# A change to a kernel

A Trainium2 kernel in raw Bass. Each change is traced through the code before it is run; then its result is given, and at the end why.

## The inputs

From the reference program:

~~~python
D_MODEL = 1024
BATCH = 1
SEQ = 2048
DEPTH = 1
EPS = 1e-6
N_BRANCHES = 3
D_SSM = 3 * D_MODEL // 4
SSM_GROUP = 16
SSM_GROUPS = D_SSM // SSM_GROUP
SSM_STATE = 64
DT_MIN = 0.001
DT_MAX = 0.1
ATTN_HEAD_DIM = 64
ATTN_HEADS_PER_GROUP = 4
ATTN_CONFIGS = ((128, 1), (512, 4), (2048, 16))
N_ATTN_HEADS = ATTN_HEADS_PER_GROUP * len(ATTN_CONFIGS)
D_ATTN = N_ATTN_HEADS * ATTN_HEAD_DIM
ATTN_BLOCK = 128
NUM_BUCKETS = 32
REL_MAX_DISTANCE = 2048
NEG_INF = -1e30
MEM_LEN = 256
MEM_HEADS = 4
MEM_HEAD_DIM = D_MODEL // 8
D_MEM = MEM_HEADS * MEM_HEAD_DIM
D_IN = 2 * D_SSM + 4 * D_ATTN + 2 * D_MEM + N_BRANCHES * D_MODEL
kernel_name = "hybrid_s5_dilated_attn_memxattn_gated"
_drawn_inputs = setup_inputs
def setup_inputs(seed: int = 0) -> dict:
    key = jax.random.key(seed)
    ks = jax.random.split(key, 32)
    f32 = jnp.float32
    def nrm(k, shape, scale):
        return jax.random.normal(k, shape, f32) * scale
    G, P, Hg = SSM_GROUPS, SSM_STATE, SSM_GROUP
    return {
        "x": nrm(ks[0], (BATCH, SEQ, D_MODEL), 1.0),
        "mem": nrm(ks[1], (BATCH, MEM_LEN, D_MODEL), 1.0),
        "norm_g": 1.0 + nrm(ks[2], (DEPTH, D_MODEL), 0.1),
        "mem_norm_g": 1.0 + nrm(ks[3], (DEPTH, D_MODEL), 0.1),
        "w_in": nrm(ks[4], (DEPTH, D_MODEL, D_IN), D_MODEL ** -0.5),
        "b_gate": nrm(ks[5], (DEPTH, N_BRANCHES * D_MODEL), 0.1),
        "ssm_lambda_re": -0.5 + nrm(ks[6], (DEPTH, G, P), 0.01),
        "ssm_lambda_im": math.pi * jnp.arange(P, dtype=f32) + nrm(ks[7], (DEPTH, G, P), 0.01),
        "ssm_log_dt": jax.random.uniform(ks[8], (DEPTH, G), f32, math.log(DT_MIN), math.log(DT_MAX)),
        "ssm_b_re": nrm(ks[9], (DEPTH, G, P, Hg), (0.5 / Hg) ** 0.5),
        "ssm_b_im": nrm(ks[10], (DEPTH, G, P, Hg), (0.5 / Hg) ** 0.5),
        "ssm_c_re": nrm(ks[11], (DEPTH, G, Hg, P), (0.5 / P) ** 0.5),
        "ssm_c_im": nrm(ks[12], (DEPTH, G, Hg, P), (0.5 / P) ** 0.5),
        "ssm_d": nrm(ks[13], (DEPTH, D_SSM), 0.5),
        "w_glu": nrm(ks[14], (DEPTH, D_SSM, D_SSM), D_SSM ** -0.5),
        "b_glu": nrm(ks[15], (DEPTH, D_SSM), 0.1),
        "w_mem_kv": nrm(ks[16], (DEPTH, D_MODEL, 2 * D_MEM), D_MODEL ** -0.5),
        "w_br_ssm": nrm(ks[17], (DEPTH, D_SSM, D_MODEL), D_SSM ** -0.5),
        "w_br_attn": nrm(ks[18], (DEPTH, D_ATTN, D_MODEL), D_ATTN ** -0.5),
        "w_br_mem": nrm(ks[19], (DEPTH, D_MEM, D_MODEL), D_MEM ** -0.5),
        "w_out": nrm(ks[20], (DEPTH, D_MODEL, D_MODEL), D_MODEL ** -0.5),
        "rel_bias": nrm(ks[21], (NUM_BUCKETS, N_ATTN_HEADS), 0.5),
        "final_norm_g": 1.0 + nrm(ks[22], (D_MODEL,), 0.1),
    }
def setup_inputs(seed=0):
    import zlib
    import numpy as np
    out = dict(_drawn_inputs(seed))
    spreads = {}
    factors = {'norm_g': 5.285,
     'mem_norm_g': 8.0,
     'b_gate': 8.0,
     'ssm_lambda_re': 64.0,
     'ssm_lambda_im': 64.0,
     'ssm_log_dt': 64.0,
     'ssm_b_re': 64.0,
     'ssm_b_im': 64.0,
     'ssm_c_re': 64.0,
     'ssm_c_im': 64.0,
     'w_glu': 6.651,
     'b_glu': 35.72,
     'rel_bias': 5.809}
    for name, (base, spread) in spreads.items():
        noise = np.random.default_rng([zlib.crc32(name.encode()), seed]).standard_normal(out[name].shape)
        drawn = base * np.exp(spread * noise) if base else spread * noise
        out[name] = jnp.asarray(drawn.astype(out[name].dtype))
    for name, factor in factors.items():
        out[name] = (out[name] * factor).astype(out[name].dtype)
    return out
~~~

## The kernel

This version passes the check below. Parts that the changes do not touch are left out, as marked.

~~~python
import math
from contextlib import ExitStack
import numpy as np
import concourse.bass as bass
from concourse import mybir
F32 = mybir.dt.float32
F32R = mybir.dt.float32r
ACT = mybir.ActivationFunctionType
ALU = mybir.AluOpType
AX = mybir.AxisListType
P = 128
D = 1024
L = 2048
KD = D // P
CW = 512
NQ = L // CW
EPS = 1e-6
D_SSM, HG, NS = 768, 16, 64
G = D_SSM // HG
GB = P // HG
# ... lines 21 to 23 left out
CH = P // HG
NC = L // CH
HD, HPG = 64, 4
DIL = (1, 4, 16)
NH = HPG * len(DIL)
NBLK = L // P
KS = D_SSM // P
MH, MD, ML = 4, 128, 256
NBUCKET, MAXD = 32, 2048
BIG = 1e30
T_U, T_ZS, T_Q, T_K, T_V, T_ZA, T_QM, T_ZM, T_G = 0, 6, 12, 18, 24, 30, 36, 40, 44
NT = 68
# ... lines 36 to 39 left out
def build_program(nc, x_t, mem_t, norm_g, mem_norm_g, final_g, w_in, w_kv, b_gate, ssm_par, ssm_d, w_glu, b_glu,
                  w_br, w_out, rel_bias, buckets, ident_c, anti_c, sign_c, steps_c, powers_c, y_out):
    ctx = ExitStack()
    with ctx:
        def sb(stack, name, shape, dt=F32):
            return stack.enter_context(nc.sbuf_tensor(name, shape, dt))
        def sem(name):
            return ctx.enter_context(nc.semaphore(name))
        def dram(name, shape):
            return nc.dram_tensor(name, shape, F32).ap()
        proj_d = dram("proj_d", [NT, P, L])
        v_d = dram("v_d", [3, P, 2 * L])
        ys_d = dram("ys_d", [KS, P, L])
        o_d = dram("o_d", [16, P, L])
        mats_d = dram("mats_d", [NU, P, UG, 5, P])
        cs_d = dram("cs_d", [NU, P, UG, 2, NC])
# ... lines 56 to 59 left out
        psum = [ctx.enter_context(nc.psum_tensor(f"bank{i}", [P, 512], F32)) for i in range(8)]
        w_raw = sb(ctx, "w_raw", [P, 2, KD, P])
        w_hi = sb(ctx, "w_hi", [P, 2, KD, P], F32R)
        w_lo = sb(ctx, "w_lo", [P, 2, KD, P], F32R)
# ... lines 64 to 66 left out
        g_in = sb(ctx, "g_in", [P, 3, KD])
        bg = sb(ctx, "bg", [P, 24])
        bglu = sb(ctx, "bglu", [P, KS])
# ... lines 70 to 73 left out
        w_split = [sem(f"w_split{s}") for s in range(2)]
        w_hi_done = sem("w_hi_done")
        consts = sem("consts")
        const_loaded = sem("const_loaded")
        block_ends = sem("block_ends")
        def load_pair(sp, n, src0, src1, kt=KD):
            for s, src in enumerate((src0, src1)):
# ... lines 81 to 101 stand in the diff
        NKV = 4
        x_loaded = [sem(f"x_loaded{i}") for i in range(2)]
        sq_ready, sq_used, root_done, rstd_done = (sem(s) for s in (
# ... lines 105 to 120 left out
        N_MAIN = m
# ... lines 122 to 132 left out
        def unit_of(m, ahead=0):
            u, part = divmod(m - M_TAB + ahead, 2)
            return (u, part) if 0 <= u < NU else (None, part)
        with ExitStack() as ph:
            h_hi = sb(ph, "h_hi", [P, KD, L], F32R)
            h_lo = sb(ph, "h_lo", [P, KD, L], F32R)
            ev = sb(ph, "ev", [P, 2, L])
            with ExitStack() as pn:
                xa = sb(pn, "xa", [P, KD, CW])
                sq = sb(pn, "sq", [P, 4, CW])
                rstd = sb(pn, "rstd", [P, 2, CW])
# ... lines 144 to 170 left out
            with nc.Block() as block:
                @block.sync
                def _(sp):
# ... lines 174 to 180 left out
                    for j, (w, src, cols, _, _) in enumerate(jobs):
                        if j >= 2:
                            sp.wait_ge(h_ready, 2 * (j - 1))
                        sp.dma_start(xbuf[j % 2][:, :, 0:w], src[:, :, cols]).then_inc(x_loaded[j % 2], 16)
                        if j < NKV:
                            load_pair(sp, j, w_kv[2 * j], w_kv[2 * j + 1])
                    pairs = [(tiles(i, 0), tiles(i, 1)) for _, _, n, tiles, _ in segments for i in range(n)]
# ... lines 188 to 497 left out
                def _(pe):
                    pe.wait_ge(consts, 2)
                    def sum_squares(j):
# ... lines 501 to 503 left out
                        for k in range(KD):
                            pe.wait_ge(sq_ready, 8 * j + k + 1)
                            mm = nc.tensor.matmul(psum[2 + j % 2][:, 0:w], ones[:, :], sq[:, k % 4, 0:w],
                                                  start=(k == 0), stop=(k == KD - 1)).then_inc(sq_used, 1)
                    def memory_kv(n):
                        for s in range(2):
                            pe.wait_ge(w_split[s], n + 1)
                        mcol = L - CW
                        for s in range(2):
                            if n < 2:
                                pairs = [(wt(s, k), (h_hi[:, k, mcol:mcol + ML], h_lo[:, k, mcol:mcol + ML]))
                                         for k in range(KD)]
                                out = psum[4 + n][:, ML * s:ML * (s + 1)]
                            else:
                                tok = slice(mcol + P * s, mcol + P * (s + 1))
                                pairs = [((h_hi[:, k, tok], h_lo[:, k, tok]), (w_hi[:, :, k, :], w_lo[:, :, k, :]))
                                         for k in range(KD)]
                                out = psum[4 + n][:, ML * s:ML * (s + 1)].rearrange("p (a b) -> p a b", a=2)
                            three_pass(out, pairs).then_inc(kv_mm, 1)
                    def table_window(m, s):
# ... lines 524 to 526 left out
                        if u is not None and part == 1:
                            pe.wait_ge(ca_ready, u + 1)
                            pe.wait_ge(bank_free, 8 * m)
                            for g in range(UG):
                                mm = nc.tensor.matmul(psum[7][0:HG, P * g:P * (g + 1)], bb[:, g, :],
                                                      ca[:, g, 0:CH, :], start=True, stop=True)
                            mm.then_inc(k_mm, 1)
                        u, part = unit_of(m, -2)
                        if u is not None and part == 0:
                            pe.wait_ge(ba_ready, u + 1)
                            pe.wait_ge(bank_free, 8 * m)
                            for half, b in ((0, ba), (1, bas)):
                                for g in range(UG):
                                    mm = nc.tensor.transpose(psum[6 + half][:, P * g:P * (g + 1)],
                                                             b[:, g, :, :].rearrange("p s h -> p (s h)"), ident[:, :])
                                mm.then_inc(bt_mm, 1)
# ... lines 543 to 559 left out
                    for kind, m0, n, tiles, r in segments:
                        for i in range(n):
                            m = m0 + i
                            for s in range(2):
                                table_window(m, s)
                                pe.wait_ge(w_split[s], NKV + m + 1)
                                if kind == "value":
                                    pe.wait_ge(w_split[1], NKV + m + 1)
                                for c in range(NQ):
# ... lines 569 to 579 left out
                                    if kind != "value":
                                        cols = slice(CW * c, CW * (c + 1))
                                        mm = three_pass(bank[:, :], [(wt(s, k), (h_hi[:, k, cols], h_lo[:, k, cols]))
                                                                     for k in range(KD)])
                                        mm.then_inc(mm_done, 1)
                                        continue
                                    for half in range(2):
                                        b = 2 * (4 * s + c) + half
                                        res, blk = divmod(b, NBLK // r)
                                        first = res + r * P * blk
                                        tok = slice(first, first + r * (P - 1) + 1, r)
                                        out = bank[:, 256 * half:256 * (half + 1)].rearrange(
                                            "p (a b) -> p a b", a=2)
                                        mm = three_pass(out, [((h_hi[:, k, tok], h_lo[:, k, tok]),
                                                               (w_hi[:, :, k, :], w_lo[:, :, k, :]))
                                                              for k in range(KD)])
                                    mm.then_inc(mm_done, 1)
        mats_loaded = [sem(f"mats_loaded{i}") for i in range(2)]
        v_mm, turned, w_sum, scanned, state_done, y_mm, y_out_done = (sem(a) for a in (
            "v_mm", "turned", "w_sum", "scanned", "state_done", "y_mm", "y_out_done"))
        ys_stored = [sem(f"ys_stored{i}") for i in range(2)]
        BLOADS = 2 * 3 + CH
        with ExitStack() as ph:
            mats = sb(ph, "mats", [P, 2, GB, 5, P])
            csb = sb(ph, "csb", [P, 2, GB, 2, NC])
# ... lines 605 to 615 stand in the diff
                    for b in range(NB):
                        i = b % 2
                        if b >= 2:
                            sp.wait_ge(y_mm, GB * (b - 1))
                        for part in range(2):
                            gs = slice(UG * part, UG * (part + 1))
                            sp.dma_start(mats[:, i, gs, :, :], mats_d[2 * b + part]).then_inc(mats_loaded[i], 16)
                            sp.dma_start(csb[:, i, gs, :, :], cs_d[2 * b + part]).then_inc(mats_loaded[i], 16)
                            sp.dma_start(m8b[:, i, gs], m8_d[2 * b + part]).then_inc(mats_loaded[i], 16)
                        src = proj_d[T_U + b].rearrange("(g h) (s c) -> s h g c", g=GB, s=CH)
                        for t in range(CH):
# ... lines 627 to 650 stand in the diff
                                dve.wait_ge(mats_loaded[b % 2], 16 * BLOADS * (b // 2 + 1))
                            dve.wait_ge(v_mm, q + 1)
# ... lines 653 to 671 stand in the diff
                            if g == 0:
                                pe.wait_ge(mats_loaded[b % 2], 16 * BLOADS * (b // 2 + 1))
# ... lines 674 to 680 stand in the diff
                        if q >= LAG:
                            q2 = q - LAG
# ... lines 683 to 689 stand in the diff
                            for part in range(2):
                                mm = nc.tensor.matmul(y[:, 1:NC], mats[:, b % 2, g, 2 + part, :],
                                                      xz[:, q2 % R, part, 0:NC - 1], start=False, stop=(part == 1))
                            mm.then_inc(y_mm, 1)
                @block.scalar
                def _(act):
                    for b in range(NB):
                        for g in range(GB):
                            q = GB * b + g
# ... lines 699 to 705 stand in the diff
                        for t in range(CH):
                            act.dma_start(dst[t], yb[HG * t:HG * (t + 1), b % 2, :, :]).then_inc(ys_stored[b % 2], 16)
                    for i in range(2):
# ... lines 709 to 725 left out
        with ExitStack() as ph:
            oT = sb(ph, "oT", [P, NH // 2, L])
            qk = sb(ph, "qk", [P, 2, 2, L])
            with ExitStack() as pa:
# ... lines 730 to 743 left out
                with nc.Block() as block:
                    @block.sync
                    def _(sp):
# ... lines 747 to 749 left out
                        for pair in range(2):
                            for a, t in enumerate((T_Q, T_K)):
                                sp.dma_start(qk[:, pair, a, :], proj_d[t + pair]).then_inc(qk_loaded[pair], 16)
# ... lines 753 to 757 left out
                        for h in range(NH):
                            row = bias_d[h // HPG, h]
                            src = bass.AP(row.tensor, row.offset, [[1, P], [1, 256]])
                            sp.dma_start(mirrored[:, h, :], src).then_inc(bias_loaded, 16)
                        sp.wait_ge(bias_turned, NH // 2)
                        sp.dma_start(vg[:, 1, :, :].rearrange("p b c -> p (b c)"), v_d[1]).then_inc(vg_loaded[1], 16)
                        for pair in range(2, NH // 2):
                            n = sum(1 for b in batches if b[0] < 2 * (pair - 1))
                            sp.wait_ge(s_mm, n)
                            for a, t in enumerate((T_Q, T_K)):
                                sp.dma_start(qk[:, pair % 2, a, :], proj_d[t + pair]).then_inc(
# ... lines 769 to 785 left out
                    def _(pe):
# ... lines 787 to 796 left out
                        def scores(t):
                            h, g, blocks, nk = batches[t]
                            pair, half = divmod(h, 2)
                            rows = slice(64 * half, 64 * half + 64)
                            pe.wait_ge(qk_loaded[pair % 2], 32 * (pair // 2 + 1))
# ... lines 802 to 1024 left out
        with ExitStack() as ph:
# ... lines 1026 to 1034 left out
            with nc.Block() as block:
# ... lines 1036 to 1044 left out
                def _(pool):
                    for h in range(MH):
                        pool.wait_ge(mo_out, MB * (h + 1))
                        pool.dma_start(o_d[12 + h], zm[:, h % 2, :]).then_inc(om_kept[h % 2], 16)
# ... lines 1049 to 1051 left out
                def _(pe):
                    def scores(t):
# ... lines 1054 to 1057 left out
                        for i in range(2):
                            q = qm[:, h % 2, P * (2 * b + i):P * (2 * b + i + 1)]
                            mm = nc.tensor.matmul(psum[t % 2][:, ML * i:ML * (i + 1)], q, k_mem[:, h, :],
                                                  start=True, stop=True)
                        mm.then_inc(ms_mm, 1)
                    def turn(t):
# ... lines 1064 to 1066 left out
                        for kb in range(2):
                            for i in range(2):
                                mm = nc.tensor.transpose(psum[2 + t % 2][:, P * (2 * kb + i):P * (2 * kb + i + 1)],
                                                         em[:, t % 4, i, P * kb:P * (kb + 1)], ident[:, :])
                        mm.then_inc(mt_mm, 1)
                    def output(t):
# ... lines 1073 to 1076 left out
                        for kb in range(2):
                            mm = nc.tensor.matmul(psum[4 + t % 2][:, 0:2 * P], v_mem[:, kb, MD * h:MD * (h + 1)],
                                                  pt[:, t % 3, kb, :], start=(kb == 0), stop=(kb == 1))
                        mm.then_inc(mo_mm, 1)
# ... lines 1081 to 1088 left out
                def _(dve):
# ... lines 1090 to 1105 left out
                    def gate(t):
                        h, b = divmod(t, MB)
# ... lines 1108 to 1119 left out
                def _(act):
# ... lines 1121 to 1128 left out
                    def keep_turned(t):
# ... lines 1130 to 1132 left out
                        nc.scalar.activation(pt[:, t % 3, :, :].rearrange("p a b -> p (a b)"), psum[2 + t % 2][:, :],
                                             ACT.Copy).then_inc(mt_out, 1)
                    for t in range(NT_M + 2):
                        if t < NT_M:
# ... lines 1137 to 1143 stand in the diff
        os_kept = [sem(f"os_kept{i}") for i in range(2)]
        N_GLU = NKV + N_MAIN
# ... lines 1146 to 1166 stand in the diff
                        pool.dma_start(zs[:, n, :], proj_d[T_ZS + n]).then_inc(zs_loaded[n], 16)
                    for n in range(KS):
                        i = n % 2
                        pool.wait_ge(g_z, NQ * (n + 1))
                        pool.dma_start(o_d[n], zs[:, i, :]).then_inc(os_kept[i], 16)
                        if n + 2 < KS:
                            pool.wait_ge(os_kept[i], 16 * (n // 2 + 1))
                            pool.dma_start(zs[:, i, :], proj_d[T_ZS + n + 2]).then_inc(zs_loaded[i], 16)
                    for i in range(2):
# ... lines 1176 to 1184 stand in the diff
                            act.wait_ge(g_mm, u + 1)
                            if u >= 2:
                                act.wait_ge(g_y, u - 1)
                            nc.scalar.activation(sg[:, u % 2, :], psum[4 * (n % 2) + c][:, :], ACT.Sigmoid,
                                                 bias=bglu[:, n:n + 1]).then_inc(g_sig, 1)
# ... lines 1190 to 1207 stand in the diff
                                    :, CW // NC * c:CW // NC * (c + 1), :]
                                nc.vector.tensor_tensor(z, y.rearrange("p (s c) -> p s c", c=NC), z,
                                                        ALU.mult).then_inc(g_z, 1)
                            if pair < 2:
                                split_pair(dve, N_GLU + pair + 1, lambda s: (g_mm, 8 * pair + 4 * s + 4), KS,
# ... lines 1213 to 1225 stand in the diff
                                for k in range(KS)]).then_inc(g_mm, 1)
        NBR, NOUT = D // P, D // (2 * P)
        N_MRG = N_GLU + 3
        o_loaded, o_hi_done, o_split = sem("o_loaded"), sem("o_hi_done"), sem("o_split")
# ... lines 1230 to 1232 left out
        b_mm, b_gated, b_sum, m_hi_done, m_split = (sem(a) for a in (
            "b_mm", "b_gated", "b_sum", "m_hi_done", "m_split"))
        p_mm, y_sum, y_sq, y_acc, f_mm, f_root, f_rstd, y_out_ready = (sem(a) for a in (
# ... lines 1236 to 1242 stand in the diff
            m_hi = sb(ph, "m_hi", [P, KD, CW], F32R)
            m_lo = sb(ph, "m_lo", [P, KD, CW], F32R)
            xq = sb(ph, "xq", [P, KD, CW])
            tb = sb(ph, "tb", [P, CW])
            sqb = sb(ph, "sqb", [P, CW])
# ... lines 1248 to 1272 stand in the diff
                def _(pool):
                    for q in range(NQ):
                        for n in range(NBR):
                            u = NBR * q + n
                            if u >= 2:
                                pool.wait_ge(b_sum, u - 1)
                            src = proj_d[T_G:NT].rearrange("(b n) p c -> n p b c", b=3)
                            pool.dma_start(gt[:, u % 2, :, :], src[n][:, :, chunk_cols(q)]).then_inc(
                                gt_loaded[u % 2], 16)
                            if n == 2 and q:
                                pool.wait_ge(y_out_ready, KD * q)
                                pool.dma_start(y_out[:, :, chunk_cols(q - 1)], xq[:, :, :]).then_inc(y_kept, 16)
                    pool.wait_ge(y_out_ready, KD * NQ)
                    pool.dma_start(y_out[:, :, chunk_cols(NQ - 1)], xq[:, :, :]).then_inc(y_kept, 16)
                    pool.wait_ge(y_kept, 16 * NQ)
                @block.tensor
                def _(pe):
                    def total(q):
                        pe.wait_ge(y_acc, KD * (q + 1))
                        nc.tensor.matmul(psum[7][:, :], ones[:, :], acc[:, :], start=True, stop=True).then_inc(f_mm, 1)
                    for q in range(NQ):
                        for n in range(NBR):
                            u = NBR * q + n
                            for s in range(2):
                                pe.wait_ge(w_split[s], N_MRG + 12 * q + n + 1)
                            if n == 0:
                                pe.wait_ge(o_split, 4 * (q + 1))
                            for b, (k0, k1) in enumerate(BR):
# ... lines 1301 to 1330 stand in the diff
                                             scale=1.0 / D).then_inc(f_root, 1)
                    for piece in range(4):
                        split_hi(0, piece)
                    for q in range(NQ):
                        for n in range(NBR):
                            u = NBR * q + n
                            act.wait_ge(b_sum, u + 1)
                            if n == 0 and q:
                                act.wait_ge(p_mm, KD * q)
                            nc.scalar.activation(m_hi[:, n, :], tb[:, :], ACT.Copy).then_inc(m_hi_done, 1)
                            if n == 0 and q:
                                root(q - 1)
                        for n in range(KD):
                            u = KD * q + n
# ... lines 1345 to 1348 left out
                            if n % 2 and q + 1 < NQ:
                                split_hi(q + 1, n // 2)
                    root(NQ - 1)
                @block.vector
                def _(dve):
# ... lines 1354 to 1360 stand in the diff
                        nc.vector.reciprocal(rs[:, :], rs[:, :]).then_inc(f_rstd, 1)
                        dve.wait_ge(f_rstd, q + 1)
# ... lines 1363 to 1380 stand in the diff
                            dve.wait_ge(gt_loaded[u % 2], 16 * (u // 2 + 1))
                            gates = gt[:, u % 2, :, :]
                            for b in range(3):
# ... lines 1384 to 1390 stand in the diff
                            dve.wait_ge(b_half, u + 1)
                            if u:
                                dve.wait_ge(m_split, u)
                            nc.vector.tensor_tensor(tb[:, :], gates[:, 0, :], gates[:, 2, :],
                                                    ALU.add).then_inc(b_sum, 1)
                            dve.wait_ge(m_hi_done, u + 1)
                            nc.vector.tensor_tensor(m_lo[:, n, :], tb[:, :], m_hi[:, n, :].bitcast(F32),
                                                    ALU.subtract).then_inc(m_split, 1)
# ... lines 1399 to 1401 left out
                        for n in range(KD):
                            u = KD * q + n
# ... lines 1404 to 1415 stand in the diff
                                    dve.wait_ge(f_mm, q)
                                nc.vector.tensor_copy(acc[:, :], sqb[:, :]).then_inc(y_acc, 1)
                            else:
                                dve.wait_ge(y_acc, u)
                                nc.vector.tensor_tensor(acc[:, :], acc[:, :], sqb[:, :], ALU.add).then_inc(y_acc, 1)
                            if n % 2 and q + 1 < NQ:
                                split_lo(q + 1, n // 2)
                    normalise(NQ - 1)
# ... lines 1424 to 1475 left out
        "w_glu": tiles(i["w_glu"][0]), "b_glu": by_channel(i["b_glu"][0]),
# ... lines 1477 to 1494 left out
~~~

## The check

Each version is built for the chip and then run in the instruction-level simulator with its race detector on. The run must end, and the outputs must be finite and agree with the reference within bounds. A version can fail by a data race, a semaphore race, a deadlock, NaN or inf, wrong values, a read of memory that it has not written, or a refusal by the build. The simulator fills memory that was never written with NaN and refuses most reads of bytes that still belong to an earlier tile.

## Change 1, to the kernel above

~~~diff
--- before.py
+++ after.py
@@ -81,21 +81,21 @@
                 if not (isinstance(n, int) and n == 0):
                     sp.wait_ge(w_split[s], n)
                 sp.dma_start(w_raw[:, s, 0:kt, :], src).then_inc(w_loaded[s], 16)
-        def split_pair(dve, n, used, kt=KD, slots=(0, 1)):
+        def split_pair(dve, n, used, kt=KD, slots=(0, 1), into=(w_hi, w_lo)):
             for s in slots:
                 dve.wait_ge(w_loaded[s], 16 * (n + 1))
                 if used is not None:
                     dve.wait_ge(*used(s))
-                nc.vector.tensor_copy(w_hi[:, s, 0:kt, :], w_raw[:, s, 0:kt, :]).then_inc(w_hi_done, 1)
+                hi, lo = (t[:, s, 0:kt, :] for t in into)
+                nc.vector.tensor_copy(hi, w_raw[:, s, 0:kt, :]).then_inc(w_hi_done, 1)
                 dve.wait_ge(w_hi_done, 2 * n + s + 1)
-                nc.vector.tensor_tensor(w_lo[:, s, 0:kt, :], w_raw[:, s, 0:kt, :],
-                                        w_hi[:, s, 0:kt, :].bitcast(F32), ALU.subtract).then_inc(w_split[s], 1)
-        def three_pass(out, pairs):
+                nc.vector.tensor_tensor(lo, w_raw[:, s, 0:kt, :], hi.bitcast(F32), ALU.subtract).then_inc(w_split[s], 1)
+        def three_pass(out, pairs, start=True, stop=True):
             last = None
             for n, ((ah, al), (bh, bl)) in enumerate(pairs):
-                nc.tensor.matmul(out, ah, bh, start=(n == 0), stop=False)
+                nc.tensor.matmul(out, ah, bh, start=(start and n == 0), stop=False)
                 nc.tensor.matmul(out, ah, bl, start=False, stop=False)
-                last = nc.tensor.matmul(out, al, bh, start=False, stop=(n == len(pairs) - 1))
+                last = nc.tensor.matmul(out, al, bh, start=False, stop=(stop and n == len(pairs) - 1))
             return last
         def wt(s, k, cols=slice(0, P)):
             return w_hi[:, s, k, cols], w_lo[:, s, k, cols]
@@ -605,11 +605,11 @@
             m8b = sb(ph, "m8b", [P, 2, GB])
             ub = sb(ph, "ub", [P, 2, GB, NC])
             yb = sb(ph, "yb", [P, 2, GB, NC])
-            tv = sb(ph, "tv", [P, 3, 2, NC])
-            wv = sb(ph, "wv", [P, 3, NC])
-            zv = sb(ph, "zv", [P, 3, NC])
-            xz = sb(ph, "xz", [P, 3, 2, NC])
-            R = 3
+            tv = sb(ph, "tv", [P, 4, 2, NC])
+            wv = sb(ph, "wv", [P, 4, NC])
+            zv = sb(ph, "zv", [P, 4, NC])
+            xz = sb(ph, "xz", [P, 4, 2, NC])
+            R = 4
             with nc.Block() as block:
                 @block.sync
                 def _(sp):
@@ -627,24 +627,15 @@
                             sp.dma_start(ub[HG * t:HG * (t + 1), i, :, :], src[t]).then_inc(mats_loaded[i], 16)
                 @block.gpsimd
                 def _(pool):
-                    for q in range(G + 1):
-                        if q < G:
-                            pool.wait_ge(turned, q + 1)
-                            if q >= R:
-                                pool.wait_ge(scanned, q - R + 1)
-                            nc.gpsimd.tensor_tensor(wv[:, q % R, :], tv[:, q % R, 0, :], tv[:, q % R, 1, :],
-                                                    ALU.add).then_inc(w_sum, 1)
-                        if q >= 1:
-                            g = q - 1
-                            pool.wait_ge(scanned, g + 1)
-                            if g >= R:
-                                pool.wait_ge(y_mm, g - R + 1)
-                            z = zv[:, g % R, :].unsqueeze(1).to_broadcast((P, 2, NC))
-                            nc.gpsimd.tensor_tensor(xz[:, g % R, :, :], csb[:, g // GB % 2, g % GB, :, :], z,
-                                                    ALU.mult).then_inc(state_done, 1)
+                    for q in range(G):
+                        pool.wait_ge(turned, q + 1)
+                        if q >= R:
+                            pool.wait_ge(scanned, q - R + 1)
+                        nc.gpsimd.tensor_tensor(wv[:, q % R, :], tv[:, q % R, 0, :], tv[:, q % R, 1, :],
+                                                ALU.add).then_inc(w_sum, 1)
                 @block.vector
                 def _(dve):
-                    for q in range(G + 1):
+                    for q in range(G + 2):
                         if q < G:
                             if q % GB == 0:
                                 b = q // GB
@@ -653,19 +644,25 @@
                             if q >= R:
                                 dve.wait_ge(w_sum, q - R + 1)
                             nc.vector.tensor_tensor(tv[:, q % R, :, :],
-                                                    psum[q % R][:, :].rearrange("p (a c) -> p a c", a=2),
+                                                    psum[q % 4][:, :].rearrange("p (a c) -> p a c", a=2),
                                                     csb[:, q // GB % 2, q % GB, :, :], ALU.mult).then_inc(turned, 1)
-                        if q >= 1:
-                            g = q - 1
+                        if q >= 2:
+                            g = q - 2
                             dve.wait_ge(w_sum, g + 1)
                             if g >= R:
                                 dve.wait_ge(state_done, g - R + 1)
                             m = m8b[:, g // GB % 2, g % GB:g % GB + 1].to_broadcast((P, NC))
                             nc.vector.tensor_tensor_scan(zv[:, g % R, :], m, wv[:, g % R, :], 0.0,
                                                          ALU.mult, ALU.add).then_inc(scanned, 1)
+                            dve.wait_ge(scanned, g + 1)
+                            if g >= R:
+                                dve.wait_ge(y_mm, g - R + 1)
+                            z = zv[:, g % R, :].unsqueeze(1).to_broadcast((P, 2, NC))
+                            nc.vector.tensor_tensor(xz[:, g % R, :, :], csb[:, g // GB % 2, g % GB, :, :], z,
+                                                    ALU.mult).then_inc(state_done, 1)
                 @block.tensor
                 def _(pe):
-                    LAG = 2
+                    LAG = 3
                     for q in range(G + LAG):
                         if q < G:
                             b, g = divmod(q, GB)
@@ -674,7 +671,7 @@
                             if q >= R:
                                 pe.wait_ge(turned, q - R + 1)
                             for half in range(2):
-                                mm = nc.tensor.matmul(psum[q % R][:, NC * half:NC * (half + 1)],
+                                mm = nc.tensor.matmul(psum[q % 4][:, NC * half:NC * (half + 1)],
                                                       mats[:, b % 2, g, half, :], ub[:, b % 2, g, :],
                                                       start=True, stop=True)
                             mm.then_inc(v_mm, 1)
@@ -683,7 +680,7 @@
                             b, g = divmod(q2, GB)
                             if q2 >= R:
                                 pe.wait_ge(y_out_done, q2 - R + 1)
-                            y = psum[3 + q2 % R]
+                            y = psum[4 + q2 % 4]
                             nc.tensor.matmul(y[:, 0:NC], mats[:, b % 2, g, 4, :], ub[:, b % 2, g, :],
                                              start=True, stop=False)
                             pe.wait_ge(state_done, q2 + 1)
@@ -699,7 +696,7 @@
                             act.wait_ge(y_mm, q + 1)
                             if g == 0 and b >= 2:
                                 act.wait_ge(ys_stored[b % 2], 16 * CH * (b // 2))
-                            nc.scalar.activation(yb[:, b % 2, g, :], psum[3 + q % R][:, 0:NC],
+                            nc.scalar.activation(yb[:, b % 2, g, :], psum[4 + q % 4][:, 0:NC],
                                                  ACT.Gelu_apprx_tanh).then_inc(y_out_done, 1)
                         act.wait_ge(y_out_done, GB * (b + 1))
                         dst = ys_d[b].rearrange("(g h) (s c) -> s h g c", g=GB, s=CH)
@@ -1137,7 +1134,7 @@
                             exponentials(t)
                         if t >= 2:
                             keep_turned(t - 2)
-        yr_loaded = [sem(f"yr_loaded{i}") for i in range(2)]
+        yr_loaded = [sem(f"yr_loaded{c}") for c in range(NQ)]
         ys_hi_done, ys_split = sem("ys_hi_done"), sem("ys_split")
         g_mm, g_sig, g_y, g_z = sem("g_mm"), sem("g_sig"), sem("g_y"), sem("g_z")
         zs_loaded = [sem(f"zs_loaded{i}") for i in range(2)]
@@ -1146,21 +1143,20 @@
         with ExitStack() as ph:
             ys_hi = sb(ph, "ys_hi", [P, KS, L], F32R)
             ys_lo = sb(ph, "ys_lo", [P, KS, L], F32R)
-            yr = sb(ph, "yr", [P, 2, L])
+            yr = sb(ph, "yr", [P, KS, L])
             sg = sb(ph, "sg", [P, 2, CW])
             zs = sb(ph, "zs", [P, 2, L])
             with nc.Block() as block:
                 @block.sync
                 def _(sp):
-                    for i in range(2 * KS):
-                        if i in (0, 1, KS + 2):
-                            pair = min(i, 2)
-                            load_pair(sp, N_GLU + pair, w_glu[2 * pair], w_glu[2 * pair + 1], KS)
-                        if 2 <= i < 2 + KS:
-                            sp.wait_ge(ys_split, i - 1)
-                        elif i >= 2:
-                            sp.wait_ge(g_z, NQ * (i - 1 - KS))
-                        sp.dma_start(yr[:, i % 2, :], ys_d[i % KS]).then_inc(yr_loaded[i % 2], 16)
+                    for c in range(NQ):
+                        cols = slice(CW * c, CW * (c + 1))
+                        sp.dma_start(yr[:, :, cols], ys_d[:, :, cols].rearrange("k p c -> p k c")).then_inc(
+                            yr_loaded[c], 16)
+                        if c == 0:
+                            load_pair(sp, N_GLU, w_glu[0], w_glu[1], KS)
+                    for pair in (1, 2):
+                        load_pair(sp, N_GLU + pair, w_glu[2 * pair], w_glu[2 * pair + 1], KS)
                 @block.gpsimd
                 def _(pool):
                     for n in range(2):
@@ -1176,9 +1172,10 @@
                         pool.wait_ge(os_kept[i], 16 * KS // 2)
                 @block.scalar
                 def _(act):
-                    for k in range(KS):
-                        act.wait_ge(yr_loaded[k % 2], 16 * (k // 2 + 1))
-                        nc.scalar.activation(ys_hi[:, k, :], yr[:, k % 2, :], ACT.Copy).then_inc(ys_hi_done, 1)
+                    for c in range(NQ):
+                        act.wait_ge(yr_loaded[c], 16)
+                        cols = slice(CW * c, CW * (c + 1))
+                        nc.scalar.activation(ys_hi[:, :, cols], yr[:, :, cols], ACT.Copy).then_inc(ys_hi_done, 1)
                     for n in range(KS):
                         for c in range(NQ):
                             u = NQ * n + c
@@ -1190,18 +1187,18 @@
                 @block.vector
                 def _(dve):
                     split_pair(dve, N_GLU, lambda s: (mm_done, 8 * N_MAIN), KS)
-                    for k in range(KS):
-                        dve.wait_ge(ys_hi_done, k + 1)
-                        nc.vector.tensor_tensor(ys_lo[:, k, :], yr[:, k % 2, :], ys_hi[:, k, :].bitcast(F32),
+                    for c in range(NQ):
+                        dve.wait_ge(ys_hi_done, c + 1)
+                        cols = slice(CW * c, CW * (c + 1))
+                        nc.vector.tensor_tensor(ys_lo[:, :, cols], yr[:, :, cols], ys_hi[:, :, cols].bitcast(F32),
                                                 ALU.subtract).then_inc(ys_split, 1)
                     for pair in range(3):
                         for n in (2 * pair, 2 * pair + 1):
-                            dve.wait_ge(yr_loaded[n % 2], 16 * ((KS + n) // 2 + 1))
                             dve.wait_ge(zs_loaded[n % 2], 16 * (n // 2 + 1))
                             for c in range(NQ):
                                 u = NQ * n + c
                                 dve.wait_ge(g_sig, u + 1)
-                                y = yr[:, n % 2, CW * c:CW * (c + 1)]
+                                y = yr[:, n, CW * c:CW * (c + 1)]
                                 nc.vector.tensor_tensor(y, sg[:, u % 2, :], y, ALU.mult).then_inc(g_y, 1)
                                 dve.wait_ge(g_y, u + 1)
                                 z = zs[:, n % 2, :].rearrange("p (c s) -> p s c", s=CH)[
@@ -1213,13 +1210,14 @@
                                            (n % 2,))
                 @block.tensor
                 def _(pe):
-                    pe.wait_ge(ys_split, KS)
                     for n in range(KS):
                         s = n % 2
                         pe.wait_ge(w_split[s], N_GLU + n // 2 + 1)
                         for c in range(NQ):
                             if n >= 2:
                                 pe.wait_ge(g_sig, NQ * (n - 2) + c + 1)
+                            if n == 0:
+                                pe.wait_ge(ys_split, c + 1)
                             cols = slice(CW * c, CW * (c + 1))
                             three_pass(psum[4 * s + c][:, :], [
                                 (wt(s, k), (ys_hi[:, k, cols], ys_lo[:, k, cols]))
@@ -1236,7 +1234,9 @@
             "p_mm", "y_sum", "y_sq", "y_acc", "f_mm", "f_root", "f_rstd", "y_out_ready"))
         with ExitStack() as ph:
             KO = 16
-            orw = sb(ph, "orw", [P, KO, CW])
+            orw = sb(ph, "orw", [P, KO // 2, CW])
+            wx_hi = sb(ph, "wx_hi", [P, 2, KD, P], F32R)
+            wx_lo = sb(ph, "wx_lo", [P, 2, KD, P], F32R)
             o_hi = sb(ph, "o_hi", [P, KO, CW], F32R)
             o_lo = sb(ph, "o_lo", [P, KO, CW], F32R)
             gt = sb(ph, "gt", [P, 2, 3, CW])
@@ -1248,25 +1248,32 @@
             acc = sb(ph, "acc", [P, CW])
             rs = sb(ph, "rs", [P, CW])
             BR = ((0, 6), (6, 12), (12, 16))
+            def wq(i, s, k):
+                hi, lo = (w_hi, w_lo) if i % 2 == 0 else (wx_hi, wx_lo)
+                return hi[:, s, k, :], lo[:, s, k, :]
             def chunk_cols(q):
                 return slice(CW * q, CW * (q + 1))
             with nc.Block() as block:
                 @block.sync
                 def _(sp):
+                    def load_o(q, half):
+                        if q or half:
+                            sp.wait_ge(o_split, 4 * q + 2 * half)
+                        src = o_d[KO // 2 * half:KO // 2 * (half + 1), :, chunk_cols(q)]
+                        sp.dma_start(orw[:, :, :], src.rearrange("k p c -> p k c")).then_inc(o_loaded, 16)
                     for q in range(NQ):
                         if q == 0:
-                            sp.dma_start(orw[:, :, :], o_d[:, :, chunk_cols(0)].rearrange(
-                                "k p c -> p k c")).then_inc(o_loaded, 16)
+                            load_o(0, 0)
                         for i in range(NBR):
                             load_pair(sp, N_MRG + 12 * q + i, w_br[i, 0], w_br[i, 1])
+                            if i == 0:
+                                load_o(q, 1)
                             if i == 1:
                                 if q:
                                     sp.wait_ge(y_kept, 16 * q)
                                 sp.dma_start(xq[:, :, :], x_t[:, :, chunk_cols(q)]).then_inc(xq_loaded, 16)
                             if i == 4 and q + 1 < NQ:
-                                sp.wait_ge(o_split, 4 * (q + 1))
-                                sp.dma_start(orw[:, :, :], o_d[:, :, chunk_cols(q + 1)].rearrange(
-                                    "k p c -> p k c")).then_inc(o_loaded, 16)
+                                load_o(q + 1, 0)
                         for i in range(NOUT):
                             load_pair(sp, N_MRG + 12 * q + NBR + i, w_out[2 * i], w_out[2 * i + 1])
                 @block.gpsimd
@@ -1301,30 +1308,35 @@
                                 if u >= 2:
                                     pe.wait_ge(b_gated, 3 * (u - 2) + b + 1)
                                 three_pass(psum[3 * (n % 2) + b][:, :], [
-                                    (wt(k // 8, k % 8), (o_hi[:, k, :], o_lo[:, k, :]))
+                                    (wq(n, k // 8, k % 8), (o_hi[:, k, :], o_lo[:, k, :]))
                                     for k in range(k0, k1)]).then_inc(b_mm, 1)
                             if n == 0 and q:
                                 total(q - 1)
                         for n in range(KD):
                             pe.wait_ge(w_split[n % 2], N_MRG + 12 * q + NBR + n // 2 + 1)
                             if n == 0:
-                                pe.wait_ge(m_split, KD * (q + 1))
+                                pe.wait_ge(m_split, KD * (q + 1) - 1)
                             if n < 2 and q:
                                 pe.wait_ge(y_sum, KD * q)
                                 pe.wait_ge(f_root, q)
                             if n >= 2:
                                 pe.wait_ge(y_sum, KD * q + n - 1)
-                            three_pass(psum[6 + n % 2][:, :], [
-                                (wt(n % 2, k), (m_hi[:, k, :], m_lo[:, k, :])) for k in range(KD)]).then_inc(p_mm, 1)
+                            out = psum[6 + n % 2][:, :]
+                            parts = [(wq(NBR + n // 2, n % 2, k), (m_hi[:, k, :], m_lo[:, k, :])) for k in range(KD)]
+                            three_pass(out, parts[:-1], stop=False)
+                            if n == 0:
+                                pe.wait_ge(m_split, KD * (q + 1))
+                            three_pass(out, parts[-1:], start=False).then_inc(p_mm, 1)
                     total(NQ - 1)
                 @block.scalar
                 def _(act):
                     def split_hi(q, piece):
-                        act.wait_ge(o_loaded, 16 * (q + 1))
+                        act.wait_ge(o_loaded, 16 * (2 * q + piece // 2 + 1))
                         if q:
                             act.wait_ge(b_mm, 3 * NBR * q)
                         ks = slice(4 * piece, 4 * piece + 4)
-                        nc.scalar.activation(o_hi[:, ks, :], orw[:, ks, :], ACT.Copy).then_inc(o_hi_done, 1)
+                        rows = slice(4 * (piece % 2), 4 * (piece % 2) + 4)
+                        nc.scalar.activation(o_hi[:, ks, :], orw[:, rows, :], ACT.Copy).then_inc(o_hi_done, 1)
                     def root(q):
                         act.wait_ge(f_mm, q + 1)
                         nc.scalar.activation(rs[:, :], psum[7][:, :], ACT.Sqrt, bias=eps[:, 0:1],
@@ -1354,7 +1366,8 @@
                     def split_lo(q, piece):
                         dve.wait_ge(o_hi_done, 4 * q + piece + 1)
                         ks = slice(4 * piece, 4 * piece + 4)
-                        nc.vector.tensor_tensor(o_lo[:, ks, :], orw[:, ks, :], o_hi[:, ks, :].bitcast(F32),
+                        rows = slice(4 * (piece % 2), 4 * (piece % 2) + 4)
+                        nc.vector.tensor_tensor(o_lo[:, ks, :], orw[:, rows, :], o_hi[:, ks, :].bitcast(F32),
                                                 ALU.subtract).then_inc(o_split, 1)
                     def normalise(q):
                         dve.wait_ge(f_root, q + 1)
@@ -1363,18 +1376,22 @@
                         for n in range(KD):
                             nc.vector.scalar_tensor_tensor(xq[:, n, :], xq[:, n, :], g_in[:, 2, n:n + 1], rs[:, :],
                                                            ALU.mult, ALU.mult).then_inc(y_out_ready, 1)
-                    def used(q, i):
-                        if q == 0 and i == 0:
-                            return lambda s: (g_mm, 4 * KS)
-                        if i == 0:
-                            return lambda s: (p_mm, KD * q - 1 + s)
-                        if i <= NBR:
-                            return lambda s: (b_mm, 3 * (NBR * q + i - 1) + 2 + s)
-                        return lambda s: (p_mm, KD * q + 2 * (i - NBR - 1) + 1 + s)
+                    def split_next(i):
+                        if i >= 12 * NQ:
+                            return
+                        q, n = divmod(i - 2, 12)
+                        if i < 2:
+                            used = (lambda s: (g_mm, 4 * KS)) if i == 0 else None
+                        elif n < NBR:
+                            used = lambda s: (b_mm, 3 * (NBR * q + n) + 2 + s)
+                        else:
+                            used = lambda s: (p_mm, KD * q + 2 * (n - NBR) + 1 + s)
+                        split_pair(dve, N_MRG + i, used, into=(w_hi, w_lo) if i % 2 == 0 else (wx_hi, wx_lo))
+                    split_next(0)
                     for piece in range(4):
-                        if piece == 0:
-                            split_pair(dve, N_MRG, used(0, 0))
                         split_lo(0, piece)
+                        if piece == 1:
+                            split_next(1)
                     for q in range(NQ):
                         for n in range(NBR):
                             u = NBR * q + n
@@ -1384,7 +1401,7 @@
                                 dve.wait_ge(b_mm, 3 * u + b + 1)
                                 nc.vector.tensor_tensor(gates[:, b, :], psum[3 * (n % 2) + b][:, :], gates[:, b, :],
                                                         ALU.mult).then_inc(b_gated, 1)
-                            split_pair(dve, N_MRG + 12 * q + n + 1, used(q, n + 1))
+                            split_next(12 * q + n + 2)
                             dve.wait_ge(b_gated, 3 * (u + 1))
                             nc.vector.tensor_tensor(gates[:, 0, :], gates[:, 0, :], gates[:, 1, :],
                                                     ALU.add).then_inc(b_half, 1)
@@ -1404,12 +1421,8 @@
                             dve.wait_ge(p_mm, u + 1)
                             nc.vector.tensor_tensor(xq[:, n, :], psum[6 + n % 2][:, :], xq[:, n, :],
                                                     ALU.add).then_inc(y_sum, 1)
-                            i = NBR + n // 2 + 1
                             if n % 2:
-                                if i < 12:
-                                    split_pair(dve, N_MRG + 12 * q + i, used(q, i))
-                                elif q + 1 < NQ:
-                                    split_pair(dve, N_MRG + 12 * (q + 1), used(q + 1, 0))
+                                split_next(12 * q + NBR + n // 2 + 2)
                             dve.wait_ge(y_sq, u + 1)
                             if n == 0:
                                 if q:
~~~

### Trace

1. The diff, in order.
- `split_pair` gains `into`, and `three_pass` gains `start`/`stop`.
- SSM phase: `tv`, `wv`, `zv`, `xz` go from 3 to 4 slots, with R = 4. The state product moves from gpsimd to vector. LAG becomes 3. Banks become `q % 4` and `4 + q % 4`.
- GLU phase: `yr` holds all KS tiles and is loaded by column chunk. There are four `yr_loaded` semaphores, and `ys_hi_done`/`ys_split` count chunks.
- Merge phase: `orw` is halved, `wx_hi`/`wx_lo` are added, `load_o` fills halves, `wq` chooses a buffer by parity, `split_next` runs two pairs ahead, and the first w_out product waits for m_split in two steps.

2. `split_pair`. Could the generator unpacking pair wrong tiles? `hi, lo` come in the order of `into`, each sliced `[:, s, 0:kt, :]`, and the hi copy is awaited through `w_hi_done` 2n+s+1 before it is read. The count holds as long as pairs are split in rising n, which step 8 checks.

3. SSM on vector. At q, `tv[q%4]` waits v_mm q+1 and w_sum q-3. Then g = q-2 scans after w_sum g+1, waits scanned g+1 before reading `zv`, and waits y_mm g-3 before overwriting `xz`. At q = 6, g = 4: y_mm 1 is needed, which is y of group 0. The PE issues it at its trip 3, after state_done 1, which vector gives at q = 2. At q = 49, g = 47: y_mm 44 is needed, that is group 43, issued at PE trip 46. Its state_done 44 came at vector trip 45. No cycle arises.

4. SSM memory. Could `csb` be replaced under the moved product? The sync queue refills slot b%2 after y_mm 8(b-1), and each y follows its own state_done, so the reads are over. v writes banks 0-3 after turned q-3; y writes banks 4-7 after y_out_done q2-3. The widths are 2·256 fp32 = one bank and 256 columns. Each engine meets a bank only through a count, which closes the collision question.

5. GLU loads. `yr[:, :, cols]` chunk c is loaded once per semaphore, so `wait_ge(yr_loaded[c], 16)` means that chunk alone. Scalar makes `ys_hi`, vector subtracts, and the PE at n = 0 waits ys_split c+1 before chunk c. Later n inherit all four waits.

6. GLU overwrite. Vector writes y into `yr[:, n, ...]` after g_sig u+1. For n = 0, c = 0 that implies g_mm 1, hence ys_split 1, hence both readers of chunk 0 are done. For u = 3 it implies ys_split 4. The space is 48+48+48+4+16 = 164 KiB here. The old merge phase held 32+32+32+12+16+16+16+2+2+2+2 = 164 KiB with the same outer tiles, and the new one trades 16 KiB of `orw` for 16 KiB of `wx`. Both sizes fit wherever the old one did.

7. `orw` halves. `load_o(0,1)` waits o_split 2, given by pieces 0 and 1 of the first half. `split_hi` piece 2 waits o_loaded 32. Vector calls `split_next(1)` after piece 1; its load follows `load_o(0,1)`, whose wait is met by then. `load_o(1,0)` waits o_split 4. For q = 1, `load_o(1,1)` waits o_split 6, given at n = 3 of the output loop, and load 12 in front of it waits split 11, also at n = 3. Piece 2 at n = 5 therefore gets its data. This closes.

8. `split_next` indices. The start gives i = 0 and 1; the branch loop gives 12q+n+2, that is 12q+2 to 12q+9; the output loop gives 12q+10 to 12q+13. The order rises without gaps. The earlier user of parity i%2 is i-2: for a branch, b_mm 3u+2+s, and slot 0 (k 0-7) ends in branch 1, so the counts suit. For w_out the count is p_mm 8q+2(n-8)+1+s, also right. `wq(n, ...)` keeps parity since 12q is even.

9. Does each split find its load? In q = 0, load i waits only for split i-1, plus o_split 4 at i = 4, already met. In q = 1 the sync queue runs: load 12, `load_o(1,1)`, load 13, then `sp.wait_ge(y_kept, 16 * q)` with q = 1, then the `xq` load, and only then load 14 (i = 2). Split 13 is asked for at n = 7 of q = 0, so load 13 is in place.

10. Vector, q = 1, n = 0, u = 8. After gating three branches it calls `split_next(12*1 + 0 + 2)` = 14, which waits w_loaded of pair 14. That load stands behind y_kept 16. Before the change this place split pair 13, whose load stands before that wait.

11. Who gives y_kept 16? The pool queue, at q = 1, n = 2: u = 10, after `pool.wait_ge(b_sum, u - 1)` = b_sum 9, and then `pool.wait_ge(y_out_ready, KD * q)` = 8. The ninth b_sum is vector's own unit 8, issued after `split_next(14)` in the same loop body. Vector's instruction queue is in order, so that add cannot come before the blocked wait.

12. Might another road supply it? y_out_ready comes from `normalise(0)`, which waits f_root 1. Scalar issues `root(0)` at n = 0, q = 1, after `act.wait_ge(b_sum, u + 1)` = 9. So the second condition also rests on the same add. The left-out lines 1399-1401 cannot break this: wherever `normalise(0)` sits, f_root 1 needs b_sum 9. The only printed increments of y_kept are the pool stores, the first after b_sum 9.

13. Remaining place: the first output waits m_split 8q+7 and multiplies k = 0..6, then waits 8q+8 for k = 7, with `start=False`. This is sound.

14. Forecast: the closed cycle is vector (w_loaded of pair 14) → sync (y_kept 16) → pool (b_sum 9) → vector. It depends on no timing and is met on every schedule at the start of the second token chunk. No race, space fault or wrong value was found before it. The run should stop there without end.

Verdict before the run: it deadlocks (chance of passing: 3 in 100).

### Result

The version deadlocked.

~~~text
DeadlockException: Deadlock detected!
simulate(): machine quiescent with 5 timeline(s) still parked — deadlock:
  Core 0: PL waits for DVE, DVE waits for SP, SP waits for PL.
  Core 0: PL is stuck at I-18282 (DMACopy, kernel.py:1287): b_sum (Sem226) is 8 and must be >= 9. DVE I-21426 (TensorTensor, kernel.py:1411) would add 1, but comes 8 instructions after I-21413, where DVE is stuck; 23 more instructions would add to it.
  Core 0: DVE is stuck at I-21413 (EventSemaphore, just before kernel.py:90): w_loaded0 (Sem100) is 880 and must be >= 896. SP I-18114 (DMACopy, kernel.py:83) would add 16, but comes 1 instruction after I-18112, where SP is stuck; 33 more instructions would add to it.
  Core 0: SP is stuck at I-18112 (DMACopy, kernel.py:1274): y_kept (Sem222) is 0 and must be >= 16. PL I-18284 (DMACopy, kernel.py:1291) would add 16, but comes 1 instruction after I-18282, where PL is stuck; 3 more instructions would add to it.
  Core 0: ACT is stuck at I-20944 (EventSemaphore, just before kernel.py:1352): b_sum (Sem226) is 8 and must be >= 9. DVE I-21426 (TensorTensor, kernel.py:1411) would add 1, but comes 8 instructions after I-21413, where DVE is stuck; 23 more instructions would add to it.
  Core 0: PE is stuck at I-19074 (EventSemaphore, just before kernel.py:96): w_split0 (Sem102) is 55 and must be >= 56. DVE I-21416 (TensorTensor, kernel.py:92) would add 1, but comes 2 instructions after I-21413, where DVE is stuck; 33 more instructions would add to it.
~~~

## Trying a fix

Steps 10 and 11 found this. Vector lacks `w_loaded0` 896, pair 14's load; sync, one instruction earlier, lacks `y_kept` 16; pool lacks `b_sum` 9, which vector adds eight instructions later. The load of pair 12q+2 must precede sync's `y_kept` wait.

~~~diff
--- before.py
+++ after.py
@@ -1269,5 +1269,5 @@
                             if i == 0:
                                 load_o(q, 1)
-                            if i == 1:
+                            if i == 2:
                                 if q:
                                     sp.wait_ge(y_kept, 16 * q)
~~~

Load 14 then waits only for split 13, made at n = 7 of q = 0. Vector can add `b_sum` 9, which frees scalar's `root(0)` and pool. Vector's next split, 15, stands behind `y_kept` 16, so `normalise(0)` must run in unit 8; the left-out lines likely put it there, because the old order needed the same. No count or space changes. A later fault could still show in chunks 1 to 3. Chance of passing: 91 in 100.

The patched version passed the check.

The run confirms that nothing else stops the patched version, and its outputs agree with the reference; it was not run on a chip. The patch cures the fault: load 14 no longer stands behind `y_kept`. It gives up only the earlier place of the `xq` load in the sync queue. The try inferred that `normalise(0)` runs in unit 8; the lines that would show it are left out, and the pass agrees with that place without printing it.

## Why change 1 failed

The rule is that waits bind in order on each queue: a load must not stand behind a wait that depends on work its consumer does after asking for that load. Before change 1 the split at that place was pair 13, whose load precedes the wait. The Trainium skill's tensor engine page makes the vector queue strict FIFO; if sync and pool keep order too, a chip would hang (inferred).

The trace in hindsight. The forecast was right; steps 9 to 12 decided it. The word "only" in step 9 leaves out the o_split 2 wait of `load_o(0,1)`, which stands in front of load 1 and which step 7 had closed. Step 12 touched left-out lines 1399-1401 but did not rest on them: `root(0)` also follows b_sum 9, and the message shows ACT parked on that count. The failing run yields no outputs to compare, so it does not settle step 14's word on values. The patched version keeps the rest of the change and passed; that settles nothing about a chip.

To carry over. When a change makes a consumer ask for its buffers one step earlier, recheck every wait that stands in front of those loads on the loading queue, and follow whether that wait depends on work the consumer does only after asking.
